# A change to a kernel

A Trainium2 kernel in raw Bass for eight cores. Each change is traced through the code before it is run; then its result is given, and at the end why.

## The inputs

From the reference program:

~~~python
D_MODEL = 1024
BATCH = 8
SEQ = 4096
DEPTH = 1
MIX_WIDTH = D_MODEL
HG_HEADS = 4
HG_DK = 128
HG_DV = 128
HG_KEY_WIDTH = HG_HEADS * HG_DK
HG_VAL_WIDTH = HG_HEADS * HG_DV
HG_CHUNK = 64
ATT_HEADS = 8
ATT_KV_HEADS = 2
ATT_GROUP = ATT_HEADS // ATT_KV_HEADS
ATT_HD = 64
ATT_Q_WIDTH = ATT_HEADS * ATT_HD
ATT_KV_WIDTH = ATT_KV_HEADS * ATT_HD
WINDOW = 128
ATT_BLOCK = 128
HG_COLS = 2 * HG_KEY_WIDTH + 2 * HG_VAL_WIDTH
ATT_COLS = ATT_Q_WIDTH + 2 * ATT_KV_WIDTH
IN_COLS = HG_COLS + ATT_COLS
D_FF = 2816
CONV_W = 3
EPS = 1e-6
def setup_inputs(seed: int = 0) -> dict:
    key = jax.random.key(seed)
    ks = jax.random.split(key, 16)
    f32 = jnp.float32
    nrm = lambda k, shape, s: jax.random.normal(k, shape, f32) * s
    return {
        "x": jax.random.normal(ks[0], (BATCH, SEQ, D_MODEL), f32),
        "norm_mix_w": 1.0 + nrm(ks[1], (DEPTH, D_MODEL), 0.02),
        "w_in": nrm(ks[2], (DEPTH, D_MODEL, IN_COLS), D_MODEL ** -0.5),
        "b_attn": nrm(ks[3], (DEPTH, ATT_COLS), 0.02),
        "lb_logits": nrm(ks[4], (DEPTH + 1, HG_KEY_WIDTH), 0.1),
        "hg_norm_w": 1.0 + nrm(ks[5], (DEPTH, HG_DV), 0.02),
        "sinks": nrm(ks[6], (DEPTH, ATT_HEADS), 0.5),
        "w_out": nrm(ks[7], (DEPTH, MIX_WIDTH, D_MODEL), MIX_WIDTH ** -0.5),
        "norm_ffn_w": 1.0 + nrm(ks[8], (DEPTH, D_MODEL), 0.02),
        "w_gate": nrm(ks[9], (DEPTH, D_MODEL, D_FF), D_MODEL ** -0.5),
        "w_up": nrm(ks[10], (DEPTH, D_MODEL, D_FF), D_MODEL ** -0.5),
        "conv_w": nrm(ks[11], (DEPTH, CONV_W, D_FF), CONV_W ** -0.5),
        "conv_b": nrm(ks[12], (DEPTH, D_FF), 0.02),
        "w_down": nrm(ks[13], (DEPTH, D_FF, D_MODEL), D_FF ** -0.5),
        "final_norm_w": 1.0 + nrm(ks[14], (D_MODEL,), 0.02),
    }
~~~

## The kernel

This version passes the check below. Parts that the changes do not touch are left out, as marked.

~~~python
import os
from contextlib import ExitStack
import numpy as np
import concourse.bass as bass
import concourse.mybir as mybir
from concourse.bass_utils import run_bass_kernel_spmd
F32 = mybir.dt.float32
BF16 = mybir.dt.bfloat16
ALU = mybir.AluOpType
AF = mybir.ActivationFunctionType
P = 128
D = 1024
KC = 8
T = 512
NSUB = 4
SEQ = 4096
DFF = 2816
NFC = 22
INC = 2816
EPS = 1e-6
NW = 11
WSLOT = 2048
C_LBL = 0
C_HGW = 8
C_SINK = 9
C_BQ = 17
C_BK = 21
C_CW = 22
C_CB = 88
C_BV = 110
NCST = 238
def _tiles(specs):
    out, o = [], 0
    for (a, b) in specs:
        out.append((o, a, b))
        o += a * b
    return out
W_IN_FM = [512, 1024, 1536, 0]
W_IN_HI = 2048
W_IN_AKAV = 2560
W_IN_TILES = _tiles([(KC, 256)] * 8 + [(4, 512)] * 2 + [(KC, 256)])
W_OUT_TILES = _tiles([(4, 512)] * 4)
W_GU_TILES = _tiles([(KC, 256)] * 11)
W_DOWN_SPECS = [(nh, fg, 4 if fg < 5 else 2) for nh in range(2) for fg in range(6)]
W_DOWN_TILES = _tiles([(a, 512) for (_, _, a) in W_DOWN_SPECS])
DOWN_TILES = [(4, 0), (4, 4), (4, 8), (4, 12), (4, 16), (2, 20)]
NT = SEQ // T
SC_Q = 128 ** -0.5
N_DOWN = len(W_DOWN_TILES)
N_OUT = len(W_OUT_TILES)
N_GU = 2 * len(W_GU_TILES)
IN_CH = ["g0", "g1", "g2", "g3", "f0", "ak", "f1", "aq0", "f2", "aq1", "f3", "av", "aq2", "aq3",
         "q0", "q1", "q2", "q3", "hi0", "hi1", "hi2", "hi3"]
IN_W = [2, 3, 0, 10, 4, 1, 5, 6, 7, 8, 9]
IN_SEQ = IN_CH[:17] + ["T0"] + IN_CH[17:18] + ["T1"] + IN_CH[18:]
IN_BANKS = [(0, 2, 3, 6, 7)[i % 5] for i in range(14)] + [(0, 3)[i % 2] for i in range(10)]
N_IN = len(IN_CH)
def in_bank(name):
    return IN_BANKS[IN_SEQ.index(name)]
def last_in_bank(bank, end=len(IN_SEQ)):
    had = [IN_SEQ[i] for i in range(end) if IN_BANKS[i] == bank]
    return had[-1] if had else None
def in_tile(name):
    kind, i = name.rstrip("0123"), int(name[-1]) if name[-1].isdigit() else 0
    return {"f": 0, "g": 2, "aq": 4, "q": 6}[kind] + i // 2 if kind in ("f", "g", "aq", "q") else {"hi": 8, "ak": 10, "av": 10}[kind]
def w_base(t):
    return 0 if t == 0 else len(IN_W) + N_OUT + N_GU + (t - 1) * (len(IN_W) + N_DOWN + N_OUT + N_GU)
def w_in_at(t, tile):
    return w_base(t) + IN_W.index(tile)
def w_down_at(t, nh, ti):
    if t + 1 == NT:
        return w_base(NT) + nh * 6 + ti
    return w_base(t + 1) + len(IN_W) + nh * (6 + N_OUT) + ti
def w_out_at(t, i):
    return w_base(t) + len(IN_W) + (6 if t > 0 else 0) + i
def w_gu_at(t, g, up):
    return w_base(t) + len(IN_W) + (N_DOWN if t > 0 else 0) + N_OUT + 2 * g + up
def n_s(t, s):
    return 4 * t + s + 1
def n_in(t, name):
    return N_IN * t + IN_CH.index(name) + 1
def n_c(t, c):
    return NFC * t + c + 1
def n_kv(t, s, ci):
    return 8 * t + 2 * s + ci + 1
def n_u(t, s, kvh):
    return 8 * t + 2 * s + kvh + 1
def n_down(t, nh, pair, ti, si):
    return 48 * t + ((nh * 2 + pair) * 6 + ti) * 2 + si + 1
def n_dend(t, nh, pair, si):
    return n_down(t, nh, pair, 5, si) if (t, nh) != (NT - 1, 1) else n_down(t, nh, pair, 2 + 3 * si, 1)
def n_dadd(t, nh, pair, si):
    return 8 * t + (nh * 2 + pair) * 2 + si + 1
def blocks_of(t, s):
    return [(1, 1)] if t == 0 and s == 0 else [(0, s), (1, 1 + s)]
def input_stage(t):
    def ch(*names):
        for n in names:
            yield ("T", t, int(n[1])) if n[0] == "T" else ("in", t, n)
# ... lines 100 to 112 left out
    yield from ch("q2")
    yield ("sc", t, 1, 0)
    yield ("pv", t, 0, 1)
    yield from ch("T0")
    yield ("aT", t, 0)
    yield from ch("q3")
    yield ("sc", t, 1, 1)
    yield ("pv", t, 1, 0)
    yield from ch("T1", "hi0")
    yield ("sc", t, 2, 0)
    yield ("pv", t, 1, 1)
    yield from ch("hi1")
    yield ("aT", t, 1)
    yield ("sc", t, 2, 1)
    yield ("pv", t, 2, 0)
    yield from ch("hi2")
    yield ("sc", t, 3, 0)
    yield ("pv", t, 2, 1)
    yield from ch("hi3")
    yield ("aT", t, 2)
    yield ("sc", t, 3, 1)
    yield ("pv", t, 3, 0)
def down_groups(t):
    for nh in range(2):
        for pair in range(2):
            if (t, nh) == (NT - 1, 1):
                order = [(ti, si) for si in range(2) for ti in range(6)]
            else:
                order = [(ti, si) for ti in range(6) for si in range(2)]
            for ti, si in order:
                r = [("dn", t, nh, pair, ti, si)]
                if ti == 5:
                    r.append(("da", t, nh, pair, si))
                yield r
def mixer_stage(t):
    groups = down_groups(t - 1) if t > 0 else iter(())
    def dn(n):
        for _ in range(n):
            yield from next(groups, [])
    def at(kind, *which):
        yield (kind, t) + which
# ... lines 154 to 160 left out
    yield from at("kv", 0, 1)
    yield from dn(2)
    yield from at("o", 0)
    yield from dn(1)
    yield from at("one", 0)
    yield from dn(2)
    yield from at("mx", 0)
    yield from at("S", 1)
    yield from at("kv", 1, 0)
    yield from dn(2)
    yield from at("kv", 1, 1)
    yield from dn(1)
    yield from at("op", 0)
    yield from at("o", 1)
    yield from dn(1)
    yield from at("one", 1)
    yield from at("n2q", 0)
    yield from dn(2)
    yield from at("mx", 1)
    yield from at("n2s", 0)
    yield from at("S", 2)
    yield from at("kv", 2, 0)
    yield from dn(2)
    yield from at("n2b", 0)
    yield from at("kv", 2, 1)
    yield from dn(2)
    yield from at("o", 2)
    yield from dn(1)
    yield from at("one", 2)
    yield from dn(2)
    yield from at("mx", 2)
    yield from at("S", 3)
    yield from at("kv", 3, 0)
    yield from dn(2)
    yield from at("op", 1)
    yield from at("kv", 3, 1)
    yield from at("n2q", 1)
    yield from dn(2)
    yield from at("o", 3)
    yield from dn(1)
    yield from at("one", 3)
    yield from at("n2s", 1)
    yield from dn(2)
    yield from at("mx", 3)
    yield from dn(3)
    yield from at("n2b", 1)
    yield from dn(2)
    yield from at("op", 2)
    yield from at("n2q", 2)
    yield from dn(2)
    yield from at("op", 3)
    yield from at("n2s", 2)
    yield from at("n2q", 3)
    yield from dn(2)
    yield from at("n2b", 2)
# ... lines 216 to 220 left out
def ffn_stage(t):
    side = {}
    def put(rnd, *piece):
        side.setdefault(rnd, []).append(piece)
    for s in range(NSUB):
        if t > 0:
            put(2 * s, "fq", t - 1, s)
            put(2 * s + 1, "fs", t - 1, s)
            put(2 * s + 2, "st", t - 1, s)
        if t + 1 < NT:
            put(2 * s + 3, "x", t + 1, s)
            put(3 * s + 8, "n1q", t + 1, s)
            put(3 * s + 9, "n1s", t + 1, s)
            put(3 * s + 11, "n1b", t + 1, s)
# ... lines 235 to 243 left out
def plan():
    for s in range(NSUB + 2):
        if s < NSUB:
            yield ("n1q", 0, s)
        if 1 <= s <= NSUB:
            yield ("n1s", 0, s - 1)
            yield ("n1b", 0, s - 1)
    yield ("masks", 0)
    for t in range(NT):
        yield from input_stage(t)
        yield from mixer_stage(t)
        yield from ffn_stage(t)
    for r in down_groups(NT - 1):
        yield from r
        if r[-1][0] == "da" and r[-1][2] == 1:
            s = 2 * r[-1][3] + r[-1][4]
            yield ("fq", NT - 1, s)
            yield ("fs", NT - 1, s)
            yield ("st", NT - 1, s)
def build_nc():
    nc = bass.Bass("TRN2", target_bir_lowering=False)
    x_d = nc.dram_tensor("x", [SEQ, D], F32, kind="ExternalInput").ap()
    win_d = nc.dram_tensor("w_in", [P, KC * INC], F32, kind="ExternalInput").ap()
    wout_d = nc.dram_tensor("w_out", [P, KC * D], F32, kind="ExternalInput").ap()
    wg_d = nc.dram_tensor("w_gate", [P, KC * DFF], F32, kind="ExternalInput").ap()
    wu_d = nc.dram_tensor("w_up", [P, KC * DFF], F32, kind="ExternalInput").ap()
    wd_d = nc.dram_tensor("w_down", [P, NFC * D], F32, kind="ExternalInput").ap()
    nw_d = nc.dram_tensor("nw3", [P, 3, D], F32, kind="ExternalInput").ap()
    cst_d = nc.dram_tensor("cst", [P, NCST], F32, kind="ExternalInput").ap()
    out_d = nc.dram_tensor("out", [SEQ, D], F32, kind="ExternalOutput").ap()
    scr_cols = KC * INC + KC * D + 2 * KC * DFF + NFC * D
    scr_d = nc.dram_tensor("wscr", [P, scr_cols], BF16, kind="Internal").ap()
    stream = []
    copy_at, copies = {}, 0
    def stream_add(mat, src, tiles, ti):
        nonlocal copies
        o, a, b = tiles[ti]
        first = (mat, ti) not in copy_at
        if first:
            copy_at[mat, ti] = copies
            copies += a * b
        stream.append((src[:, o:o + a * b], a, b, copy_at[mat, ti], first))
# ... lines 286 to 303 left out
    for j, (_, _, _, at, first) in enumerate(stream):
# ... lines 305 to 308 left out
    with ExitStack() as es:
        def sb(name, shape, dt):
            return es.enter_context(nc.sbuf_tensor(name, shape, dt))
        def sem(name):
            return es.enter_context(nc.semaphore(name))
# ... lines 314 to 317 left out
        nw3 = sb("nw3s", [P, 3, D], F32)
# ... lines 319 to 321 left out
        ident = sb("ident", [P, P], BF16)
        ones = sb("ones", [P, P], BF16)
        scanmask = sb("scanmask", [P, T], F32)
        hmask = sb("hmask", [P, 4, P], F32)
        amask = sb("amask", [P, 2, 4, P], BF16)
        shared = sb("shared", [P, 8 * T + 4], F32)
        eb = sb("eb", [P, 4, T], F32)
        qtT = sb("qtT", [P, 4, T], BF16)
        ktT = sb("ktT", [P, 4, T], BF16)
# ... lines 331 to 336 left out
        sTm = [sb(f"sTm{i}", [P, 4, P], BF16) for i in range(2)]
# ... lines 338 to 343 left out
        PT = [sb(f"PT{i}", [P, 2, 512], BF16) for i in range(2)]
        den = sb("den", [P, 8], F32)
        oatt = sb("oatt", [P, 512], BF16)
        mixA = sb("mixA", [P, 4, T], BF16)
        carry = sb("carry", [P, NFC, 2], F32)
        actT = sb("actT", [P, NFC, T], BF16)
        ps_all = es.enter_context(nc.psum_tensor("ps", [P, 8, 512], F32))
        fA = [shared[:, i * T:(i + 1) * T] for i in range(4)]
        fB, fC = ([shared[:, (4 + 2 * n + i) * T:(5 + 2 * n + i) * T] for i in range(2)] for n in range(2))
        vT = shared[:, 0:4 * T].bitcast(BF16).rearrange("p (c t) -> p c t", t=T)
        Gb = [shared[:, 4 * T + i * (T + 2):4 * T + (i + 1) * (T + 2)] for i in range(2)]
        cA = [shared[:, 6 * T + 4 + i * T:6 * T + 4 + (i + 1) * T] for i in range(2)]
        mixH = uT[:, 0:4, :]
        slb = [rs, t1]
        ps = [ps_all[:, i, :] for i in range(8)]
        def psb(i):
            return ps[i].bitcast(BF16).rearrange("p (c t) -> p c t", t=P)
        def heads(ap):
            return ap.rearrange("p (h t) -> p h t", t=P)
        lb, oml = cns[:, 0:4], cns[:, 4:8]
        esink, bq8, tmp4 = cns[:, 12:20], cns[:, 20:24], cns[:, 24:28]
        lnoml, nhalf = cns[:, 28:32], cns[:, 32:33]
        hgw = cst[:, C_HGW:C_HGW + 1]
        bk = cst[:, C_BK:C_BK + 1]
        convw = cst[:, C_CW:C_CW + 66].rearrange("p (c j) -> p c j", j=3)
        convb = cst[:, C_CB:C_CB + NFC]
        bv = cst[:, C_BV:C_BV + 128].rearrange("p (a d) -> p a d", d=64)
        d_cst, d_nw = sem("d_cst"), sem("d_nw")
        d_x = [[sem(f"d_x{b}{s}") for s in range(NSUB)] for b in range(2)]
        d_x0 = [sem(f"d_xf{s}") for s in range(NSUB)]
        d_ol = [sem(f"d_ol{s}") for s in range(NSUB)]
# ... lines 375 to 384 left out
        a_fA, a_fB, a_fC, a_fX, a_eb = sem("a_fA"), sem("a_fB"), sem("a_fC"), sem("a_fX"), sem("a_eb")
        a_gs, a_ktok = sem("a_gs"), sem("a_ktok")
        a_aq, a_vt, a_ak, a_akc = sem("a_aq"), sem("a_vt"), sem("a_ak"), sem("a_akc")
        a_Sbf, a_osq, a_rl, a_rs = sem("a_Sbf"), sem("a_osq"), sem("a_rl"), sem("a_rs")
        a_P, a_mxb, a_G, a_sl = sem("a_P"), sem("a_mxb"), sem("a_G"), sem("a_sl")
        v_c0, v_cst, v_mask = sem("v_c0"), sem("v_cst"), sem("v_mask")
        v_n1, v_n2, v_fin = sem("v_n1"), sem("v_n2"), sem("v_fin")
        v_fC, v_fD, v_fB, v_kt = sem("v_fC"), sem("v_fD"), sem("v_fB"), sem("v_kt")
        v_q, v_va = sem("v_q"), sem("v_va")
        v_sT, v_st, v_S, v_t1, v_mx = sem("v_sT"), sem("v_st"), sem("v_S"), sem("v_t1"), sem("v_mx")
        v_P, v_den, v_rec, v_oa = sem("v_P"), sem("v_den"), sem("v_rec"), sem("v_oa")
        v_down, v_op, v_c1, v_c2, v_act = sem("v_down"), sem("v_op"), sem("v_c1"), sem("v_c2"), sem("v_act")
        g_ms, g_id, g_cst, g_am, g_e1, g_r1 = sem("g_ms"), sem("g_id"), sem("g_cst"), sem("g_am"), sem("g_e1"), sem("g_r1")
        g_e2, g_r2, g_ef, g_rf = sem("g_e2"), sem("g_r2"), sem("g_ef"), sem("g_rf")
        g_h, g_ca, g_va0 = sem("g_h"), sem("g_ca"), sem("g_va0")
        done_with = {}
        for t in range(NT):
            for name in IN_CH:
# ... lines 403 to 412 left out
        def read_out(t, name):
            kind, i = name.rstrip("0123"), int(name[-1]) if name[-1].isdigit() else 3
            if kind == "ak":
                return a_ak, t + 1
            if kind == "T":
                return a_ktok, 2 * t + i + 1
            return {"f": a_fA, "av": v_va, "aq": a_aq, "q": v_q, "g": a_gs, "hi": a_vt}[kind], n_s(t, i)
        def bank_free(t, name):
            i = IN_SEQ.index(name)
            prev = last_in_bank(IN_BANKS[i], i)
            if prev:
                return read_out(t, prev)
            if i == 0 or t == 0:
                return None
            return [None, (a_G, n_c(t - 1, 20)), (v_act, n_c(t - 1, 20)), (a_G, n_c(t - 1, 21)), (v_act, n_c(t - 1, 21))][i]
        def score_bank(kvh):
            return (4, 6)[kvh]
        def pv_bank(kvh):
            return (2, 1)[kvh]
        def gu_banks(c):
            return ((6, 7), (4, 5), (2, 3))[c % 3]
        def casts_until(step):
            kind, t = step[0], step[1]
            if kind == "in":
                return w_in_at(t, in_tile(step[2])) + NW
            if kind == "dn" and t == 0 and step[2] == 0 and step[3] == 1 and step[5] == 0:
                return w_down_at(t, 1, step[4]) + 1
            if kind == "op" and t == 0:
                return w_out_at(t, 0) + NW
            if kind == "gu" and step[2] % 2 == 0:
                return w_gu_at(t, step[2] // 2, 0) + NW
            return 0
        def wtile(j):
            _, a, b, _, _ = stream[j]
            return wsl[j % NW][:, 0:a * b].rearrange("p (a b) -> p a b", b=b)
        def landing(j):
            if stream[j][4]:
                return d_wc[j % NW], 16 * wb_with[j]
            return d_w[j % NW], 16 * (j // NW + 1 - wb_with[j])
        def cols(s):
            return slice(s * P, (s + 1) * P)
        block = es.enter_context(nc.Block())
        @block.tensor
        def _(e):
            landed = set()
            def weights(j):
                if j not in landed:
                    landed.add(j)
                    e.wait_ge(*landing(j))
                return wtile(j)
            def norm_T(src, bank, done):
                pv = psb(bank)
                for c in range(KC):
                    i = e.transpose(out=pv[:, c, :], in_=src[:, c * P:(c + 1) * P], identity=ident[:])
                i.then_inc(done, 1)
            for step in plan():
# ... lines 469 to 636 left out
                elif kind == "gu":
# ... lines 638 to 646 left out
                        if t > 0:
                            e.wait_ge(v_down, n_dadd(t - 1, 1, 1, 1))
                    else:
                        e.wait_ge(a_G, n_c(t, c - 3))
                    for up, bank in ((0, bg), (1, bu)):
                        if c >= 3 and up:
                            e.wait_ge(v_act, n_c(t, c - 3))
# ... lines 654 to 658 left out
        def _(e):
            def square(xin, ub, n, done):
                e.activation(out=ub[:], in_=xin, func=AF.Square, accum_out=stat[:, n:n + 1]).then_inc(done, 1)
# ... lines 662 to 666 left out
            for step in plan():
# ... lines 668 to 684 left out
                elif kind == "in":
                    name = step[2]
                    src = ps[in_bank(name)]
                    ch = name.rstrip("0123")
                    h = int(name[-1]) if name[-1].isdigit() else 0
                    if ch == "f":
                        b = h % 2
                        e.wait_ge(p_in, n_in(t, name))
                        e.activation(out=fA[h], in_=src, func=AF.Exp, scale=-1.0).then_inc(a_fA, 1)
                        if h >= 2:
                            e.wait_ge(v_kt, n_s(t, h - 2))
                        e.wait_ge(a_fA, n_s(t, h))
                        e.activation(out=fB[b], in_=fA[h], func=AF.Ln, bias=1.0).then_inc(a_fB, 1)
                        e.activation(out=fC[b], in_=fA[h], func=AF.Ln, scale=lb[:, h:h + 1], bias=1.0).then_inc(a_fC, 1)
                    elif ch == "g":
                        e.wait_ge(p_in, n_in(t, name))
                        e.activation(out=gsil[:, h, :], in_=src, func=AF.Silu).then_inc(a_gs, 1)
# ... lines 702 to 709 left out
                        e.activation(out=akT[:, P:5 * P], in_=src, func=AF.Identity, bias=bk).then_inc(a_ak, 1)
                elif kind == "fx":
                    h = step[2]
                    b = h % 2
                    e.wait_ge(v_fB, n_s(t, h))
                    e.activation(out=fB[b], in_=fB[b], func=AF.Exp, scale=-1.0, bias=lnoml[:, h:h + 1]).then_inc(a_fX, 1)
                    e.activation(out=eb[:, h, :], in_=eb[:, h, :], func=AF.Exp).then_inc(a_eb, 1)
                elif kind == "T":
                    i = step[2]
# ... lines 719 to 766 left out
                    e.activation(out=vT[:, :, cols(s)], in_=psb(1), func=AF.Copy).then_inc(a_n2, 1)
                elif kind == "cva":
                    c = step[2]
                    e.wait_ge(p_g, n_c(t, c))
                    if c >= 2:
                        e.wait_ge(v_c2, n_c(t, c - 2))
                    e.activation(out=Gb[c % 2][:, 2:T + 2], in_=ps[gu_banks(c)[0]], func=AF.Copy).then_inc(a_G, 1)
                elif kind == "cvb":
                    c = step[2]
                    e.wait_ge(v_c2, n_c(t, c))
                    if c >= 2:
                        e.wait_ge(v_act, n_c(t, c - 2))
                    e.activation(out=slb[c % 2][:], in_=cA[c % 2], func=AF.Silu).then_inc(a_sl, 1)
        @block.vector
        def _(e):
# ... lines 782 to 790 left out
            for step in plan():
# ... lines 792 to 799 left out
                elif kind in ("n1s", "n2s"):
                    s = step[2]
                    if kind == "n1s" and t == 0 and s == 0:
                        e.wait_ge(d_nw, 16)
                    ready, done, nw, n = (g_r1, v_n1, 0, 4 * s + 1) if kind == "n1s" else (g_r2, v_n2, 1, 16 + 4 * s + 1)
                    e.wait_ge(ready, n_s(t, s))
                    e.scalar_tensor_tensor(out=ubf[s % 2][:], in0=xt[xb][:, s, :], scalar=stat[:, n:n + 1], in1=nw3[:, nw, :], op0=ALU.mult, op1=ALU.mult).then_inc(done, 1)
                elif kind == "in":
                    name = step[2]
                    src = ps[in_bank(name)]
                    ch = name.rstrip("0123")
                    h = int(name[-1]) if name[-1].isdigit() else 0
                    if ch == "f":
                        b = h % 2
                        e.wait_ge(a_fC, n_s(t, h))
                        e.tensor_tensor(out=fC[b], in0=fC[b], in1=fB[b], op=ALU.subtract).then_inc(v_fC, 1)
                        e.wait_ge(v_fC, n_s(t, h))
                        e.tensor_tensor_scan(out=eb[:, h, :], data0=scanmask[:], data1=fC[b], initial=0.0, op0=ALU.mult, op1=ALU.add).then_inc(v_fD, 1)
                        e.wait_ge(v_fD, n_s(t, h))
                        e.tensor_tensor(out=fB[b], in0=fB[b], in1=eb[:, h, :], op=ALU.add).then_inc(v_fB, 1)
                    elif ch == "q":
                        e.wait_ge(p_in, n_in(t, name))
                        e.wait_ge(a_eb, n_s(t, h))
# ... lines 823 to 828 left out
                            e.tensor_tensor(out=vaug[:, 1 + s, :, 0:64], in0=src[:, cols(s)].rearrange("p (a d) -> p a d", d=64), in1=bv, op=ALU.add).then_inc(v_va, 1)
                elif kind == "fx":
                    h = step[2]
                    b = h % 2
                    e.wait_ge(a_fX, n_s(t, h))
                    e.tensor_tensor(out=ktT[:, h, :], in0=fA[h], in1=fB[b], op=ALU.mult).then_inc(v_kt, 1)
                elif kind == "sc":
                    s, kvh = step[2:]
                    e.wait_ge(a_P, n_u(t, s, kvh))
# ... lines 838 to 853 left out
                elif kind == "S":
                    s = step[2]
                    e.wait_ge(p_S, n_s(t, s))
                    e.tensor_tensor(out=sTm[s % 2][:], in0=heads(ps[6]), in1=hmask[:], op=ALU.mult).then_inc(v_sT, 1)
                elif kind == "kv":
                    s, ci = step[2:]
                    last = s * P + ci * 64 + 63
# ... lines 861 to 890 left out
                    e.scalar_tensor_tensor(out=xin, in0=xin, scalar=stat[:, 32 + 4 * s + 1:32 + 4 * s + 2], in1=nw3[:, 2, :], op0=ALU.mult, op1=ALU.mult).then_inc(v_fin, 1)
                elif kind == "cvb":
                    c = step[2]
                    G, ca = Gb[c % 2], cA[c % 2]
                    e.wait_ge(g_ca, n_c(t, c))
                    e.scalar_tensor_tensor(out=ca, in0=G[:, 1:T + 1], scalar=convw[:, c, 1:2], in1=ca, op0=ALU.mult, op1=ALU.add).then_inc(v_c1, 1)
                    e.wait_ge(v_c1, n_c(t, c))
                    e.scalar_tensor_tensor(out=ca, in0=G[:, 0:T], scalar=convw[:, c, 0:1], in1=ca, op0=ALU.mult, op1=ALU.add).then_inc(v_c2, 1)
                elif kind == "cvd":
                    c = step[2]
                    e.wait_ge(p_u, n_c(t, c))
# ... lines 902 to 904 left out
        def _(e):
            asked = 0
            def cast(until):
                nonlocal asked
                for j in range(asked, min(until, len(stream))):
                    src, a, b, at, first = stream[j]
                    slot = j % NW
                    if first:
                        if j >= NW:
                            e.wait_ge(*done_with[j - NW])
                            if stream[j - NW][4]:
                                e.wait_ge(d_wb[slot], 16 * wb_with[j - NW])
                        e.dma_start(out=wsl[slot][:, 0:a * b], in_=src).then_inc(d_wc[slot], 16)
                asked = max(asked, min(until, len(stream)))
            def rstd(n, have, e1, r1, count):
                e.wait_ge(have, count)
                e.tensor_scalar(out=stat[:, n + 1:n + 2], in0=stat[:, n:n + 1], scalar1=1.0 / D, scalar2=EPS, op0=ALU.mult, op1=ALU.add).then_inc(e1, 1)
                e.wait_ge(e1, count)
                e.tensor_tensor(out=stat[:, n + 1:n + 2], in0=stat[:, n + 1:n + 2], in1=nhalf, op=ALU.pow).then_inc(r1, 1)
            def x_load(t, s):
                r0 = t * T + s * P
                if t >= 2:
                    e.wait_ge(d_o[t % 2][s], 16 * (t // 2))
                e.dma_start(out=xt[t % 2][:, s, :], in_=x_d[r0:r0 + P, :]).then_inc(d_x[t % 2][s], 16)
            cast(3)
            e.memset(nhalf, -0.5)
            e.memset(ident[:], 1.0).then_inc(g_ms, 1)
            e.wait_ge(g_ms, 1)
            e.affine_select(out=ident[:], in_=ident[:], pattern=[[-1, P]], compare_op=ALU.is_equal, fill=0.0, base=0, channel_multiplier=1).then_inc(g_id, 1)
            cast(NW)
            for step in plan():
                kind, t = step[0], step[1]
                cast(casts_until(step))
                if kind == "masks":
                    e.memset(scanmask[:], 1.0)
                    e.memset(stmp[:], 1.0).then_inc(g_ms, 1)
                    e.memset(hmask[:], 1.0).then_inc(g_ms, 1)
                    e.wait_ge(g_ms, 2)
                    e.affine_select(out=stmp[:], in_=stmp[:], pattern=[[0, 4], [-1, P]], compare_op=ALU.is_ge, fill=0.0, base=-1, channel_multiplier=1).then_inc(g_am, 1)
                    e.wait_ge(g_ms, 3)
                    e.affine_select(out=hmask[:], in_=hmask[:], pattern=[[0, 4], [1, P]], compare_op=ALU.is_ge, fill=0.0, base=0, channel_multiplier=-1).then_inc(g_ms, 1)
                    e.memset(scanmask[:].rearrange("p (c t) -> p c t", t=64)[:, :, 0:1], 0.0)
                    e.memset(ones[:], 1.0)
                    e.wait_ge(v_mask, 1)
                    e.memset(stmp[:], 1.0).then_inc(g_ms, 1)
                    e.wait_ge(g_ms, 5)
                    e.affine_select(out=stmp[:], in_=stmp[:], pattern=[[0, 4], [1, P]], compare_op=ALU.is_ge, fill=0.0, base=0, channel_multiplier=-1).then_inc(g_am, 1)
                    e.memset(hmask[0:64, :, 64:128], 0.0)
                    e.memset(Sst[:], 0.0)
                    e.memset(Sbf[0][:], 0.0)
                    e.memset(carry[:], 0.0)
                    e.memset(akT[:, 0:P], 0.0)
                    e.memset(vaug[:], 1.0).then_inc(g_cst, 1)
                elif kind == "n1q":
# ... lines 959 to 963 left out
                elif kind == "keep":
                    e.wait_ge(p_pv, 8 * t + 8)
                    e.tensor_copy(out=vaug[:, 0], in_=vaug[:, 4]).then_inc(g_va0, 1)
                elif kind == "cva":
                    c = step[2]
                    G, ca = Gb[c % 2], cA[c % 2]
                    if c >= 2:
                        e.wait_ge(v_c2, n_c(t, c - 2))
                    e.tensor_copy(out=G[:, 0:2], in_=carry[:, c, :]).then_inc(g_h, 1)
                    e.wait_ge(a_G, n_c(t, c))
                    e.wait_ge(g_h, n_c(t, c))
                    e.tensor_copy(out=carry[:, c, :], in_=G[:, T:T + 2])
                    if c >= 2:
                        e.wait_ge(a_sl, n_c(t, c - 2))
                    e.tensor_scalar(out=ca, in0=G[:, 2:T + 2], scalar1=convw[:, c, 2:3], scalar2=convb[:, c:c + 1], op0=ALU.mult, op1=ALU.add).then_inc(g_ca, 1)
                elif kind == "st" and t < NT - 1:
                    s = step[2]
                    r0 = t * T + s * P
# ... lines 982 to 986 left out
        def _(e):
            e.dma_start(out=xt[0][:, 0, :], in_=x_d[0:P, :]).then_inc(d_x0[0], 16)
            e.dma_start(out=cst[:], in_=cst_d).then_inc(d_cst, 16)
            e.dma_start(out=nw3[:], in_=nw_d).then_inc(d_nw, 16)
            for s in range(1, NSUB):
                e.dma_start(out=xt[0][:, s, :], in_=x_d[s * P:(s + 1) * P, :]).then_inc(d_x0[s], 16)
            for j, (_, a, b, at, first) in enumerate(stream):
                slot = j % NW
                tile, copy = wsl[slot][:, 0:a * b], scr_d[:, at:at + a * b]
                if first:
                    e.wait_ge(*landing(j))
                    e.dma_start(out=copy, in_=tile).then_inc(d_wb[slot], 16)
                else:
                    e.wait_ge(*done_with[j - NW])
                    if stream[j - NW][4]:
                        e.wait_ge(d_wb[slot], 16 * wb_with[j - NW])
                    by = copied_by[at]
                    e.wait_ge(d_wb[by % NW], 16 * wb_with[by])
                    e.dma_start(out=tile, in_=copy).then_inc(d_w[slot], 16)
            for s in range(NSUB):
                r0 = (NT - 1) * T + s * P
                e.wait_ge(v_fin, n_s(NT - 1, s))
                e.dma_start(out=out_d[r0:r0 + P, :], in_=xt[(NT - 1) % 2][:, s, :]).then_inc(d_ol[s], 16)
            for s in range(NSUB):
                e.wait_ge(d_o[0][s], 16 * (NT // 2))
                e.wait_ge(d_o[1][s], 16 * (NT // 2 - 1))
                e.wait_ge(d_ol[s], 16)
# ... lines 1014 to 1030 left out
    shared = {
        "w_in": np.concatenate([w_in_r[:, :, c0 + hh * 256:c0 + (hh + 1) * 256].reshape(P, -1) for c0 in W_IN_FM for hh in range(2)]
                               + [w_in_r[:, kh * 4:(kh + 1) * 4, W_IN_HI:W_IN_HI + 512].reshape(P, -1) for kh in range(2)]
                               + [w_in_r[:, :, W_IN_AKAV:W_IN_AKAV + 256].reshape(P, -1)], 1),
        "w_out": np.concatenate([w_out_r[:, kh * 4:(kh + 1) * 4, nh * 512:(nh + 1) * 512].reshape(P, -1) for nh in range(2) for kh in range(2)], 1),
        "w_gate": np.concatenate([w_gate_r[:, :, g * 256:(g + 1) * 256].reshape(P, -1) for g in range(11)], 1),
# ... lines 1037 to 1039 left out
    shared = {k: np.ascontiguousarray(v) for k, v in shared.items()}
    nw3 = np.stack([np.asarray(norm_mix_w, f)[0], np.asarray(norm_ffn_w, f)[0], np.asarray(final_norm_w, f)], 0)
# ... lines 1042 to 1058 left out
def kernel(x, norm_mix_w, w_in, b_attn, lb_logits, hg_norm_w, sinks, w_out,
           norm_ffn_w, w_gate, w_up, conv_w, conv_b, w_down, final_norm_w):
    x = np.asarray(x, np.float32)
    B = x.shape[0]
    shared = prep_inputs(x, norm_mix_w, w_in, b_attn, lb_logits, hg_norm_w, sinks, w_out,
                         norm_ffn_w, w_gate, w_up, conv_w, conv_b, w_down, final_norm_w)
# ... lines 1065 to 1073 left out
~~~

## The check

Each version is built for the chip and then run in the instruction-level simulator with its race detector on. The run must end, and the outputs must be finite and agree with the reference within bounds. A version can fail by a data race, a semaphore race, a deadlock, NaN or inf, wrong values, a read of memory that it has not written, or a refusal by the build. The simulator fills memory that was never written with NaN and refuses most reads of bytes that still belong to an earlier tile.

## Change 1, to the kernel above

~~~diff
--- before.py
+++ after.py
@@ -113,24 +113,23 @@
     yield from ch("q2")
     yield ("sc", t, 1, 0)
     yield ("pv", t, 0, 1)
-    yield from ch("T0")
+    yield from ch("T0", "q3")
+    yield ("sc", t, 1, 1)
     yield ("aT", t, 0)
-    yield from ch("q3")
-    yield ("sc", t, 1, 1)
     yield ("pv", t, 1, 0)
     yield from ch("T1", "hi0")
     yield ("sc", t, 2, 0)
     yield ("pv", t, 1, 1)
     yield from ch("hi1")
+    yield ("sc", t, 2, 1)
     yield ("aT", t, 1)
-    yield ("sc", t, 2, 1)
     yield ("pv", t, 2, 0)
     yield from ch("hi2")
     yield ("sc", t, 3, 0)
     yield ("pv", t, 2, 1)
     yield from ch("hi3")
+    yield ("sc", t, 3, 1)
     yield ("aT", t, 2)
-    yield ("sc", t, 3, 1)
     yield ("pv", t, 3, 0)
 def down_groups(t):
     for nh in range(2):
@@ -161,55 +160,54 @@
     yield from at("kv", 0, 1)
     yield from dn(2)
     yield from at("o", 0)
-    yield from dn(1)
+    yield from dn(2)
     yield from at("one", 0)
     yield from dn(2)
-    yield from at("mx", 0)
     yield from at("S", 1)
     yield from at("kv", 1, 0)
+    yield from at("mx", 0)
     yield from dn(2)
     yield from at("kv", 1, 1)
+    yield from at("o", 1)
     yield from dn(1)
     yield from at("op", 0)
-    yield from at("o", 1)
-    yield from dn(1)
     yield from at("one", 1)
     yield from at("n2q", 0)
     yield from dn(2)
-    yield from at("mx", 1)
-    yield from at("n2s", 0)
     yield from at("S", 2)
     yield from at("kv", 2, 0)
+    yield from at("mx", 1)
+    yield from dn(2)
+    yield from at("n2s", 0)
+    yield from at("kv", 2, 1)
+    yield from dn(2)
+    yield from at("o", 2)
     yield from dn(2)
     yield from at("n2b", 0)
-    yield from at("kv", 2, 1)
-    yield from dn(2)
-    yield from at("o", 2)
-    yield from dn(1)
     yield from at("one", 2)
     yield from dn(2)
-    yield from at("mx", 2)
     yield from at("S", 3)
     yield from at("kv", 3, 0)
-    yield from dn(2)
+    yield from at("mx", 2)
+    yield from dn(1)
     yield from at("op", 1)
     yield from at("kv", 3, 1)
     yield from at("n2q", 1)
-    yield from dn(2)
     yield from at("o", 3)
+    yield from dn(2)
+    yield from at("one", 3)
     yield from dn(1)
-    yield from at("one", 3)
     yield from at("n2s", 1)
     yield from dn(2)
     yield from at("mx", 3)
-    yield from dn(3)
+    yield from dn(2)
     yield from at("n2b", 1)
     yield from dn(2)
     yield from at("op", 2)
     yield from at("n2q", 2)
-    yield from dn(2)
+    yield from dn(3)
+    yield from at("n2s", 2)
     yield from at("op", 3)
-    yield from at("n2s", 2)
     yield from at("n2q", 3)
     yield from dn(2)
     yield from at("n2b", 2)
@@ -228,7 +226,7 @@
             put(2 * s + 1, "fs", t - 1, s)
             put(2 * s + 2, "st", t - 1, s)
         if t + 1 < NT:
-            put(2 * s + 3, "x", t + 1, s)
+            put(2 * s + 5, "x", t + 1, s)
             put(3 * s + 8, "n1q", t + 1, s)
             put(3 * s + 9, "n1s", t + 1, s)
             put(3 * s + 11, "n1b", t + 1, s)
@@ -322,9 +320,9 @@
         ident = sb("ident", [P, P], BF16)
         ones = sb("ones", [P, P], BF16)
         scanmask = sb("scanmask", [P, T], F32)
-        hmask = sb("hmask", [P, 4, P], F32)
+        hmask = sb("hmask", [P, P], F32)
         amask = sb("amask", [P, 2, 4, P], BF16)
-        shared = sb("shared", [P, 8 * T + 4], F32)
+        shared = sb("shared", [P, 8 * T], F32)
         eb = sb("eb", [P, 4, T], F32)
         qtT = sb("qtT", [P, 4, T], BF16)
         ktT = sb("ktT", [P, 4, T], BF16)
@@ -346,13 +344,12 @@
         oatt = sb("oatt", [P, 512], BF16)
         mixA = sb("mixA", [P, 4, T], BF16)
         carry = sb("carry", [P, NFC, 2], F32)
+        bnd = sb("bnd", [P, 3, NFC], F32)
         actT = sb("actT", [P, NFC, T], BF16)
         ps_all = es.enter_context(nc.psum_tensor("ps", [P, 8, 512], F32))
-        fA = [shared[:, i * T:(i + 1) * T] for i in range(4)]
-        fB, fC = ([shared[:, (4 + 2 * n + i) * T:(5 + 2 * n + i) * T] for i in range(2)] for n in range(2))
+        fA, fB = ([shared[:, (4 * n + i) * T:(4 * n + i + 1) * T] for i in range(4)] for n in range(2))
         vT = shared[:, 0:4 * T].bitcast(BF16).rearrange("p (c t) -> p c t", t=T)
-        Gb = [shared[:, 4 * T + i * (T + 2):4 * T + (i + 1) * (T + 2)] for i in range(2)]
-        cA = [shared[:, 6 * T + 4 + i * T:6 * T + 4 + (i + 1) * T] for i in range(2)]
+        cA = [shared[:, (4 + i) * T:(5 + i) * T] for i in range(2)]
         mixH = uT[:, 0:4, :]
         slb = [rs, t1]
         ps = [ps_all[:, i, :] for i in range(8)]
@@ -368,7 +365,7 @@
         convw = cst[:, C_CW:C_CW + 66].rearrange("p (c j) -> p c j", j=3)
         convb = cst[:, C_CB:C_CB + NFC]
         bv = cst[:, C_BV:C_BV + 128].rearrange("p (a d) -> p a d", d=64)
-        d_cst, d_nw = sem("d_cst"), sem("d_nw")
+        d_cst, d_nw, d_nw2 = sem("d_cst"), sem("d_nw"), sem("d_nw2")
         d_x = [[sem(f"d_x{b}{s}") for s in range(NSUB)] for b in range(2)]
         d_x0 = [sem(f"d_xf{s}") for s in range(NSUB)]
         d_ol = [sem(f"d_ol{s}") for s in range(NSUB)]
@@ -386,17 +383,17 @@
         a_gs, a_ktok = sem("a_gs"), sem("a_ktok")
         a_aq, a_vt, a_ak, a_akc = sem("a_aq"), sem("a_vt"), sem("a_ak"), sem("a_akc")
         a_Sbf, a_osq, a_rl, a_rs = sem("a_Sbf"), sem("a_osq"), sem("a_rl"), sem("a_rs")
-        a_P, a_mxb, a_G, a_sl = sem("a_P"), sem("a_mxb"), sem("a_G"), sem("a_sl")
+        a_P, a_mxb, a_cy, a_sl = sem("a_P"), sem("a_mxb"), sem("a_cy"), sem("a_sl")
         v_c0, v_cst, v_mask = sem("v_c0"), sem("v_cst"), sem("v_mask")
         v_n1, v_n2, v_fin = sem("v_n1"), sem("v_n2"), sem("v_fin")
         v_fC, v_fD, v_fB, v_kt = sem("v_fC"), sem("v_fD"), sem("v_fB"), sem("v_kt")
         v_q, v_va = sem("v_q"), sem("v_va")
         v_sT, v_st, v_S, v_t1, v_mx = sem("v_sT"), sem("v_st"), sem("v_S"), sem("v_t1"), sem("v_mx")
         v_P, v_den, v_rec, v_oa = sem("v_P"), sem("v_den"), sem("v_rec"), sem("v_oa")
-        v_down, v_op, v_c1, v_c2, v_act = sem("v_down"), sem("v_op"), sem("v_c1"), sem("v_c2"), sem("v_act")
+        v_down, v_op, v_c1, v_c2, v_bd, v_act = sem("v_down"), sem("v_op"), sem("v_c1"), sem("v_c2"), sem("v_bd"), sem("v_act")
         g_ms, g_id, g_cst, g_am, g_e1, g_r1 = sem("g_ms"), sem("g_id"), sem("g_cst"), sem("g_am"), sem("g_e1"), sem("g_r1")
         g_e2, g_r2, g_ef, g_rf = sem("g_e2"), sem("g_r2"), sem("g_ef"), sem("g_rf")
-        g_h, g_ca, g_va0 = sem("g_h"), sem("g_ca"), sem("g_va0")
+        g_va0, g_b1, g_b2 = sem("g_va0"), sem("g_b1"), sem("g_b2")
         done_with = {}
         for t in range(NT):
             for name in IN_CH:
@@ -424,7 +421,7 @@
                 return read_out(t, prev)
             if i == 0 or t == 0:
                 return None
-            return [None, (a_G, n_c(t - 1, 20)), (v_act, n_c(t - 1, 20)), (a_G, n_c(t - 1, 21)), (v_act, n_c(t - 1, 21))][i]
+            return [None, (a_sl, n_c(t - 1, 20)), (v_act, n_c(t - 1, 20)), (a_sl, n_c(t - 1, 21)), (v_act, n_c(t - 1, 21))][i]
         def score_bank(kvh):
             return (4, 6)[kvh]
         def pv_bank(kvh):
@@ -433,6 +430,8 @@
             return ((6, 7), (4, 5), (2, 3))[c % 3]
         def casts_until(step):
             kind, t = step[0], step[1]
+            if kind == "n1q" and t == 0:
+                return (2, 3, 5, 7)[step[2]]
             if kind == "in":
                 return w_in_at(t, in_tile(step[2])) + NW
             if kind == "dn" and t == 0 and step[2] == 0 and step[3] == 1 and step[5] == 0:
@@ -647,7 +646,7 @@
                         if t > 0:
                             e.wait_ge(v_down, n_dadd(t - 1, 1, 1, 1))
                     else:
-                        e.wait_ge(a_G, n_c(t, c - 3))
+                        e.wait_ge(v_c2, n_c(t, c - 3))
                     for up, bank in ((0, bg), (1, bu)):
                         if c >= 3 and up:
                             e.wait_ge(v_act, n_c(t, c - 3))
@@ -688,14 +687,11 @@
                     ch = name.rstrip("0123")
                     h = int(name[-1]) if name[-1].isdigit() else 0
                     if ch == "f":
-                        b = h % 2
                         e.wait_ge(p_in, n_in(t, name))
                         e.activation(out=fA[h], in_=src, func=AF.Exp, scale=-1.0).then_inc(a_fA, 1)
-                        if h >= 2:
-                            e.wait_ge(v_kt, n_s(t, h - 2))
                         e.wait_ge(a_fA, n_s(t, h))
-                        e.activation(out=fB[b], in_=fA[h], func=AF.Ln, bias=1.0).then_inc(a_fB, 1)
-                        e.activation(out=fC[b], in_=fA[h], func=AF.Ln, scale=lb[:, h:h + 1], bias=1.0).then_inc(a_fC, 1)
+                        e.activation(out=fB[h], in_=fA[h], func=AF.Ln, bias=1.0).then_inc(a_fB, 1)
+                        e.activation(out=eb[:, h, :], in_=fA[h], func=AF.Ln, scale=lb[:, h:h + 1], bias=1.0).then_inc(a_fC, 1)
                     elif ch == "g":
                         e.wait_ge(p_in, n_in(t, name))
                         e.activation(out=gsil[:, h, :], in_=src, func=AF.Silu).then_inc(a_gs, 1)
@@ -710,9 +706,8 @@
                         e.activation(out=akT[:, P:5 * P], in_=src, func=AF.Identity, bias=bk).then_inc(a_ak, 1)
                 elif kind == "fx":
                     h = step[2]
-                    b = h % 2
                     e.wait_ge(v_fB, n_s(t, h))
-                    e.activation(out=fB[b], in_=fB[b], func=AF.Exp, scale=-1.0, bias=lnoml[:, h:h + 1]).then_inc(a_fX, 1)
+                    e.activation(out=fB[h], in_=fB[h], func=AF.Exp, scale=-1.0, bias=lnoml[:, h:h + 1]).then_inc(a_fX, 1)
                     e.activation(out=eb[:, h, :], in_=eb[:, h, :], func=AF.Exp).then_inc(a_eb, 1)
                 elif kind == "T":
                     i = step[2]
@@ -767,13 +762,17 @@
                     e.activation(out=vT[:, :, cols(s)], in_=psb(1), func=AF.Copy).then_inc(a_n2, 1)
                 elif kind == "cva":
                     c = step[2]
+                    src = ps[gu_banks(c)[0]]
                     e.wait_ge(p_g, n_c(t, c))
                     if c >= 2:
-                        e.wait_ge(v_c2, n_c(t, c - 2))
-                    e.activation(out=Gb[c % 2][:, 2:T + 2], in_=ps[gu_banks(c)[0]], func=AF.Copy).then_inc(a_G, 1)
+                        e.wait_ge(a_sl, n_c(t, c - 2))
+                    e.activation(out=cA[c % 2], in_=src, func=AF.Identity, scale=convw[:, c, 2:3], bias=convb[:, c:c + 1])
+                    if c == 0 and t > 0:
+                        e.wait_ge(g_b2, t)
+                    e.activation(out=carry[:, c, :], in_=src[:, T - 2:T], func=AF.Copy).then_inc(a_cy, 1)
                 elif kind == "cvb":
                     c = step[2]
-                    e.wait_ge(v_c2, n_c(t, c))
+                    e.wait_ge(v_bd, n_c(t, c))
                     if c >= 2:
                         e.wait_ge(v_act, n_c(t, c - 2))
                     e.activation(out=slb[c % 2][:], in_=cA[c % 2], func=AF.Silu).then_inc(a_sl, 1)
@@ -801,6 +800,8 @@
                     s = step[2]
                     if kind == "n1s" and t == 0 and s == 0:
                         e.wait_ge(d_nw, 16)
+                    if kind == "n2s" and t == 0 and s == 0:
+                        e.wait_ge(d_nw2, 16)
                     ready, done, nw, n = (g_r1, v_n1, 0, 4 * s + 1) if kind == "n1s" else (g_r2, v_n2, 1, 16 + 4 * s + 1)
                     e.wait_ge(ready, n_s(t, s))
                     e.scalar_tensor_tensor(out=ubf[s % 2][:], in0=xt[xb][:, s, :], scalar=stat[:, n:n + 1], in1=nw3[:, nw, :], op0=ALU.mult, op1=ALU.mult).then_inc(done, 1)
@@ -810,13 +811,12 @@
                     ch = name.rstrip("0123")
                     h = int(name[-1]) if name[-1].isdigit() else 0
                     if ch == "f":
-                        b = h % 2
                         e.wait_ge(a_fC, n_s(t, h))
-                        e.tensor_tensor(out=fC[b], in0=fC[b], in1=fB[b], op=ALU.subtract).then_inc(v_fC, 1)
+                        e.tensor_tensor(out=eb[:, h, :], in0=eb[:, h, :], in1=fB[h], op=ALU.subtract).then_inc(v_fC, 1)
                         e.wait_ge(v_fC, n_s(t, h))
-                        e.tensor_tensor_scan(out=eb[:, h, :], data0=scanmask[:], data1=fC[b], initial=0.0, op0=ALU.mult, op1=ALU.add).then_inc(v_fD, 1)
+                        e.tensor_tensor_scan(out=eb[:, h, :], data0=scanmask[:], data1=eb[:, h, :], initial=0.0, op0=ALU.mult, op1=ALU.add).then_inc(v_fD, 1)
                         e.wait_ge(v_fD, n_s(t, h))
-                        e.tensor_tensor(out=fB[b], in0=fB[b], in1=eb[:, h, :], op=ALU.add).then_inc(v_fB, 1)
+                        e.tensor_tensor(out=fB[h], in0=fB[h], in1=eb[:, h, :], op=ALU.add).then_inc(v_fB, 1)
                     elif ch == "q":
                         e.wait_ge(p_in, n_in(t, name))
                         e.wait_ge(a_eb, n_s(t, h))
@@ -829,9 +829,8 @@
                             e.tensor_tensor(out=vaug[:, 1 + s, :, 0:64], in0=src[:, cols(s)].rearrange("p (a d) -> p a d", d=64), in1=bv, op=ALU.add).then_inc(v_va, 1)
                 elif kind == "fx":
                     h = step[2]
-                    b = h % 2
                     e.wait_ge(a_fX, n_s(t, h))
-                    e.tensor_tensor(out=ktT[:, h, :], in0=fA[h], in1=fB[b], op=ALU.mult).then_inc(v_kt, 1)
+                    e.tensor_tensor(out=ktT[:, h, :], in0=fA[h], in1=fB[h], op=ALU.mult).then_inc(v_kt, 1)
                 elif kind == "sc":
                     s, kvh = step[2:]
                     e.wait_ge(a_P, n_u(t, s, kvh))
@@ -854,7 +853,7 @@
                 elif kind == "S":
                     s = step[2]
                     e.wait_ge(p_S, n_s(t, s))
-                    e.tensor_tensor(out=sTm[s % 2][:], in0=heads(ps[6]), in1=hmask[:], op=ALU.mult).then_inc(v_sT, 1)
+                    e.tensor_tensor(out=sTm[s % 2][:], in0=heads(ps[6]), in1=hmask[:].unsqueeze(1).to_broadcast([P, 4, P]), op=ALU.mult).then_inc(v_sT, 1)
                 elif kind == "kv":
                     s, ci = step[2:]
                     last = s * P + ci * 64 + 63
@@ -891,11 +890,14 @@
                     e.scalar_tensor_tensor(out=xin, in0=xin, scalar=stat[:, 32 + 4 * s + 1:32 + 4 * s + 2], in1=nw3[:, 2, :], op0=ALU.mult, op1=ALU.mult).then_inc(v_fin, 1)
                 elif kind == "cvb":
                     c = step[2]
-                    G, ca = Gb[c % 2], cA[c % 2]
-                    e.wait_ge(g_ca, n_c(t, c))
-                    e.scalar_tensor_tensor(out=ca, in0=G[:, 1:T + 1], scalar=convw[:, c, 1:2], in1=ca, op0=ALU.mult, op1=ALU.add).then_inc(v_c1, 1)
+                    src, ca = ps[gu_banks(c)[0]], cA[c % 2]
+                    e.wait_ge(a_cy, n_c(t, c))
+                    e.scalar_tensor_tensor(out=ca[:, 1:T], in0=src[:, 0:T - 1], scalar=convw[:, c, 1:2], in1=ca[:, 1:T], op0=ALU.mult, op1=ALU.add).then_inc(v_c1, 1)
                     e.wait_ge(v_c1, n_c(t, c))
-                    e.scalar_tensor_tensor(out=ca, in0=G[:, 0:T], scalar=convw[:, c, 0:1], in1=ca, op0=ALU.mult, op1=ALU.add).then_inc(v_c2, 1)
+                    e.scalar_tensor_tensor(out=ca[:, 2:T], in0=src[:, 0:T - 2], scalar=convw[:, c, 0:1], in1=ca[:, 2:T], op0=ALU.mult, op1=ALU.add).then_inc(v_c2, 1)
+                    if c == 0 and t > 0:
+                        e.wait_ge(g_b2, t)
+                    e.tensor_tensor(out=ca[:, 0:2], in0=ca[:, 0:2], in1=bnd[:, 1:3, c], op=ALU.add).then_inc(v_bd, 1)
                 elif kind == "cvd":
                     c = step[2]
                     e.wait_ge(p_u, n_c(t, c))
@@ -926,33 +928,33 @@
                 if t >= 2:
                     e.wait_ge(d_o[t % 2][s], 16 * (t // 2))
                 e.dma_start(out=xt[t % 2][:, s, :], in_=x_d[r0:r0 + P, :]).then_inc(d_x[t % 2][s], 16)
-            cast(3)
+            cast(1)
             e.memset(nhalf, -0.5)
             e.memset(ident[:], 1.0).then_inc(g_ms, 1)
             e.wait_ge(g_ms, 1)
             e.affine_select(out=ident[:], in_=ident[:], pattern=[[-1, P]], compare_op=ALU.is_equal, fill=0.0, base=0, channel_multiplier=1).then_inc(g_id, 1)
-            cast(NW)
             for step in plan():
                 kind, t = step[0], step[1]
                 cast(casts_until(step))
                 if kind == "masks":
+                    cast(NW)
                     e.memset(scanmask[:], 1.0)
                     e.memset(stmp[:], 1.0).then_inc(g_ms, 1)
                     e.memset(hmask[:], 1.0).then_inc(g_ms, 1)
                     e.wait_ge(g_ms, 2)
                     e.affine_select(out=stmp[:], in_=stmp[:], pattern=[[0, 4], [-1, P]], compare_op=ALU.is_ge, fill=0.0, base=-1, channel_multiplier=1).then_inc(g_am, 1)
                     e.wait_ge(g_ms, 3)
-                    e.affine_select(out=hmask[:], in_=hmask[:], pattern=[[0, 4], [1, P]], compare_op=ALU.is_ge, fill=0.0, base=0, channel_multiplier=-1).then_inc(g_ms, 1)
+                    e.affine_select(out=hmask[:], in_=hmask[:], pattern=[[1, P]], compare_op=ALU.is_ge, fill=0.0, base=0, channel_multiplier=-1).then_inc(g_ms, 1)
                     e.memset(scanmask[:].rearrange("p (c t) -> p c t", t=64)[:, :, 0:1], 0.0)
                     e.memset(ones[:], 1.0)
                     e.wait_ge(v_mask, 1)
                     e.memset(stmp[:], 1.0).then_inc(g_ms, 1)
                     e.wait_ge(g_ms, 5)
                     e.affine_select(out=stmp[:], in_=stmp[:], pattern=[[0, 4], [1, P]], compare_op=ALU.is_ge, fill=0.0, base=0, channel_multiplier=-1).then_inc(g_am, 1)
-                    e.memset(hmask[0:64, :, 64:128], 0.0)
+                    e.memset(hmask[0:64, 64:128], 0.0)
                     e.memset(Sst[:], 0.0)
                     e.memset(Sbf[0][:], 0.0)
-                    e.memset(carry[:], 0.0)
+                    e.memset(bnd[:], 0.0)
                     e.memset(akT[:, 0:P], 0.0)
                     e.memset(vaug[:], 1.0).then_inc(g_cst, 1)
                 elif kind == "n1q":
@@ -964,18 +966,14 @@
                 elif kind == "keep":
                     e.wait_ge(p_pv, 8 * t + 8)
                     e.tensor_copy(out=vaug[:, 0], in_=vaug[:, 4]).then_inc(g_va0, 1)
-                elif kind == "cva":
-                    c = step[2]
-                    G, ca = Gb[c % 2], cA[c % 2]
-                    if c >= 2:
-                        e.wait_ge(v_c2, n_c(t, c - 2))
-                    e.tensor_copy(out=G[:, 0:2], in_=carry[:, c, :]).then_inc(g_h, 1)
-                    e.wait_ge(a_G, n_c(t, c))
-                    e.wait_ge(g_h, n_c(t, c))
-                    e.tensor_copy(out=carry[:, c, :], in_=G[:, T:T + 2])
-                    if c >= 2:
-                        e.wait_ge(a_sl, n_c(t, c - 2))
-                    e.tensor_scalar(out=ca, in0=G[:, 2:T + 2], scalar1=convw[:, c, 2:3], scalar2=convb[:, c:c + 1], op0=ALU.mult, op1=ALU.add).then_inc(g_ca, 1)
+                    if t > 0:
+                        e.wait_ge(v_bd, n_c(t - 1, NFC - 1))
+                        e.wait_ge(a_cy, n_c(t - 1, NFC - 1))
+                        e.tensor_tensor(out=bnd[:, 0, :], in0=carry[:, :, 0], in1=convw[:, :, 0], op=ALU.mult).then_inc(g_b1, 1)
+                        e.tensor_tensor(out=bnd[:, 1, :], in0=carry[:, :, 1], in1=convw[:, :, 1], op=ALU.mult).then_inc(g_b1, 1)
+                        e.tensor_tensor(out=bnd[:, 2, :], in0=carry[:, :, 1], in1=convw[:, :, 0], op=ALU.mult)
+                        e.wait_ge(g_b1, 2 * t)
+                        e.tensor_tensor(out=bnd[:, 1, :], in0=bnd[:, 1, :], in1=bnd[:, 0, :], op=ALU.add).then_inc(g_b2, 1)
                 elif kind == "st" and t < NT - 1:
                     s = step[2]
                     r0 = t * T + s * P
@@ -987,11 +985,13 @@
         def _(e):
             e.dma_start(out=xt[0][:, 0, :], in_=x_d[0:P, :]).then_inc(d_x0[0], 16)
             e.dma_start(out=cst[:], in_=cst_d).then_inc(d_cst, 16)
-            e.dma_start(out=nw3[:], in_=nw_d).then_inc(d_nw, 16)
+            e.dma_start(out=nw3[:, 0, :], in_=nw_d[:, 0, :]).then_inc(d_nw, 16)
             for s in range(1, NSUB):
                 e.dma_start(out=xt[0][:, s, :], in_=x_d[s * P:(s + 1) * P, :]).then_inc(d_x0[s], 16)
             for j, (_, a, b, at, first) in enumerate(stream):
                 slot = j % NW
+                if j == 4:
+                    e.dma_start(out=nw3[:, 1:3, :], in_=nw_d[:, 1:3, :]).then_inc(d_nw2, 16)
                 tile, copy = wsl[slot][:, 0:a * b], scr_d[:, at:at + a * b]
                 if first:
                     e.wait_ge(*landing(j))
~~~

### Trace

1. The hunks, in order.
   - input_stage: `sc(s,1)` moves ahead of `aT(s-1)` for s = 1, 2, 3.
   - mixer_stage: `mx`, `o`, `n2s`, `n2b` and `op` move, and the `dn` counts change.
   - ffn_stage: `x` goes from round 2s+3 to 2s+5.
   - Buffers: `hmask` becomes [P, P], `shared` becomes 8T wide, `bnd` [P,3,22] is new. `fB` gets four slots, `fC` and `Gb` go, `cA` is at 4T and 5T.
   - Semaphores: `d_nw2`, `a_cy`, `v_bd`, `g_b1`, `g_b2` are added; `a_G`, `g_h`, `g_ca` go. `bank_free` and the PE gate wait change.
   - Casts at start: `cast(1)`, then 2, 3, 5, 7, then `cast(NW)` in masks.
   - ACT: `fB[h]`, Ln into `eb`; the convolution's first tap moves from Pool to ACT, with a carry copy.
   - DVE: in-place scan on `eb`, broadcast `hmask`, taps read from PSUM, boundary add.
   - Pool: boundary products in `keep`.
   - Sync: `nw3` is loaded in two parts.

2. Space. `hmask` shrinks by 1536 bytes per partition, `shared` by 16; `bnd` adds 264. The total falls. `fB[3]` covers 7T to 8T, exactly the end of `shared`.

3. Convolution arithmetic. The old form gave ca[i] = G[i+2]w2 + b + G[i+1]w1 + G[i]w0. The new one gives src·w2 + b over T, adds src[0:T-1]·w1 to ca[1:T] and src[0:T-2]·w0 to ca[2:T]. Missing are carry1·w1 + carry0·w0 at column 0 and carry1·w0 at column 1. `bnd[:,1]` = carry1·w1 + carry0·w0 and `bnd[:,2]` = carry1·w0, added to `ca[:, 0:2]`. Carry is `src[:, T - 2:T]`. All terms match. At t=0 `bnd` is the memset zero.

4. `cA` ordering. Does DVE see the Identity result, which has no increment? ACT issues Identity, then the carry copy with `a_cy`; DVE waits `a_cy`. The Trainium skill (ScalarE/VectorE queues in its PSUM page) calls these queues strict FIFO, so the later activation's completion stands behind the earlier one. DVE's c1 writes ca[1:T], and `e.wait_ge(v_c1, n_c(t, c))` precedes both c2 and the add, which reads ca[1]. The add and c2 touch disjoint columns. `v_bd` comes after c2 on the same in-order engine, and ACT's Silu waits `v_bd`.

5. Reuse of `cA`. For c=2, ACT waits `a_sl` n_c(t,0); Silu of c=0 itself waited `v_bd`, so both DVE writers and the reader are finished. The wait is by ACT on ACT's own increment, so `cvb(c-2)` must precede `cva(c)` in the plan. Those plan lines are left out (ffn_stage). Nothing printed contradicts the order.

6. PSUM gate banks. Readers are now ACT twice, then DVE twice after `a_cy`. PE waits `v_c2` n_c(t,c-3): for c=3, bank 6, the last DVE read of c=0 is done, and the ACT reads precede it. The up bank still waits `v_act`. At the next tile `bank_free` index 1 is bank 2 (c=20, 20%3=2) and index 3 is bank 6 (c=21); `a_sl` for those follows `v_bd`, hence `v_c2`. Bank 4's last gate is c=19, read by DVE before c=21's reads; PE reaches `a_sl` 21 at the fourth input chunk, and the attention scores need later chunks (aq, ak). No two engines share a bank unordered.

7. Operand rules. ACT takes pointer scale and bias [P,1] from `cst`. DVE's `scalar_tensor_tensor` has one PSUM tensor (`src`) and one SBUF tensor, within the skill's limit of one PSUM input. Pool's products use only SBUF: carry (step 2), convw (step 3), `bnd`. `hmask` broadcast is a zero step on a read.

8. Carry and `bnd` across tiles. At tile t=1, `keep` waits `v_bd` and `a_cy` at n_c(0,21) = 22, so all DVE reads of `bnd` and all carry writes are done. Two `g_b1` increments meet `2 * t` = 2; the third product needs no wait for its write. The fourth raises `g_b2` to 1. ACT at c=0 waits `g_b2` ≥ 1 before overwriting carry, DVE before reading `bnd`. At t=7: `g_b1` 14, `g_b2` 7. Could a skipped final `keep` leave 7 unreachable? The yield of `keep` is among the left-out mixer or input lines; no printed condition skips it. The third product reads carry before the fourth op on each Pool core, and full completion of the fourth covers all cores.

9. First reads at t=0. `carry` lost its memset; its first reader is `keep` at t=1, after all 22 columns were written. `bnd` is cleared before the `vaug` memset that carries `g_cst`. DVE writes into `vaug` and updates zeroed state long before `cvb`; its exact wait on `g_cst` is left out, yet it must cover the earlier `bnd` memset as it does `Sst`.

10. Gate path. ACT writes `fB[h]` and `eb[:,h]`, signals `a_fC`; DVE subtracts, waits `v_fC`, scans in place, waits `v_fD`, adds into `fB[h]`. The scan's output and `data1` are the same pattern, each element read before its own write. The dropped `v_kt` wait guarded the two-slot `fB`; four slots make it idle. Is ACT's new write to `eb` ordered after tile t-1's DVE `kv` reads? They come before `mx(3)` on the same in-order engine, and from there `op(3)`, n2, gu, `p_g`, Silu `a_sl` 21 follow, which PE waits before f0 reaches ACT through `p_in`. The same chain protects `fB[0]`, `fB[1]` against old `cA`, and `cA` against `ktT` reads.

11. Plan moves. The `dn` changes are +1, -1, +1, -1, then 2 and 1 rearranged, -1, +1: net zero, so 48 groups still run. `sc(1,1)` follows `pv(0,1)`, so a two-deep PT is free, and `aT(0)` still precedes `pv(1,0)`, which refills `oatt`. `mx(0)` still precedes `o(1)` and `op(0)`. `n2b(0)` precedes `n2q(2)`, and `n2b(1)` precedes `n2q(3)`, so the junk square into `ubf` stays clear. `n2s(2)` before `op(3)` needs only `op(2)`. `S(1)` and `kv(1,0)` ahead of `mx(0)` could deadlock only through a bank wait in left-out PE lines; `S` itself uses bank 6.

12. Loads. `x(t+1,s)` at round 2s+5 comes after `st` at 2s+2 and before `n1q` at 3s+8 (s=3: 11 against 17). Startup: sync's j=4 `nw3` load follows copies 0 to 3, whose casts come with n1q steps 0 to 2 (counts 2, 3, 5). None of these waits on `d_nw2`; DVE takes `d_nw2` only at n2s. Row 2 is read later on the same DVE stream.

13. Masks. `g_ms` runs 1 (ident), 2, 3, 4, 5 as before; the `hmask` corner memset follows the wait for 5, which includes the affine_select's increment. The DVE broadcast of one [P,P] mask equals four copies.

14. Weighing. No certain fault follows from printed lines. The riskiest new access is DVE's read of the gate bank in c2, closed by PE's `e.wait_ge(v_c2, n_c(t, c - 3))`. Residual doubt lies in a deadlock through left-out plan order or bank waits. The forecast is that the version passes.

Verdict before the run: it passes the check (chance of passing: 79 in 100).

### Result

The version passed the check. It also gave the right result on a Trainium2 chip.

## Why change 1 passed

A near version failed with a data race:

~~~text
PsumBankConflict: PSUM bank conflict (core 0): DVE READ(ps) and the earlier Activation READ(ps) both use PSUM bank 6, partitions 0-31, and nothing orders them: the earlier instruction is Activation instruction #89 and engine DVE is only synchronized with Activation instructions through #88.
Prior Instruction I-10732 : ACT Activation out=[dt.float32@carry_set:[[44, 128], [1, 2]]] in=[dt.float32@ps_set+3582:[[4096, 128], [1, 2]], 0, 1, 0] func=ActivationFunctionType.Copy  update:S[a_cy]++1
[cut]
~~~

From that version to this one:

~~~diff
--- before.py
+++ after.py
@@ -384,5 +384,5 @@
         a_aq, a_vt, a_ak, a_akc = sem("a_aq"), sem("a_vt"), sem("a_ak"), sem("a_akc")
         a_Sbf, a_osq, a_rl, a_rs = sem("a_Sbf"), sem("a_osq"), sem("a_rl"), sem("a_rs")
-        a_P, a_mxb, a_ca, a_cy, a_sl = sem("a_P"), sem("a_mxb"), sem("a_ca"), sem("a_cy"), sem("a_sl")
+        a_P, a_mxb, a_cy, a_sl = sem("a_P"), sem("a_mxb"), sem("a_cy"), sem("a_sl")
         v_c0, v_cst, v_mask = sem("v_c0"), sem("v_cst"), sem("v_mask")
         v_n1, v_n2, v_fin = sem("v_n1"), sem("v_n2"), sem("v_fin")
@@ -648,5 +648,4 @@
                     else:
                         e.wait_ge(v_c2, n_c(t, c - 3))
-                        e.wait_ge(a_cy, n_c(t, c - 3))
                     for up, bank in ((0, bg), (1, bu)):
                         if c >= 3 and up:
@@ -768,5 +767,5 @@
                     if c >= 2:
                         e.wait_ge(a_sl, n_c(t, c - 2))
-                    e.activation(out=cA[c % 2], in_=src, func=AF.Identity, scale=convw[:, c, 2:3], bias=convb[:, c:c + 1]).then_inc(a_ca, 1)
+                    e.activation(out=cA[c % 2], in_=src, func=AF.Identity, scale=convw[:, c, 2:3], bias=convb[:, c:c + 1])
                     if c == 0 and t > 0:
                         e.wait_ge(g_b2, t)
@@ -893,5 +892,5 @@
                     c = step[2]
                     src, ca = ps[gu_banks(c)[0]], cA[c % 2]
-                    e.wait_ge(a_ca, n_c(t, c))
+                    e.wait_ge(a_cy, n_c(t, c))
                     e.scalar_tensor_tensor(out=ca[:, 1:T], in0=src[:, 0:T - 1], scalar=convw[:, c, 1:2], in1=ca[:, 1:T], op0=ALU.mult, op1=ALU.add).then_inc(v_c1, 1)
                     e.wait_ge(v_c1, n_c(t, c))
~~~

Moving the convolution's first tap to ScalarE leaves three instructions per chunk `c` that read a gate bank before DVE's c2: the `Identity`, the carry copy of `src[:, T - 2:T]`, and DVE's c1. The easiest break is c1 starting while the carry copy still reads the same bank. `e.wait_ge(a_cy, n_c(t, c))` prevents this: `a_cy` is raised by the carry copy, the later of the two activations, so both ACT reads are over before DVE reads.

The near version waited on `a_ca`, raised by the `Identity`. Its message names Activation #89, which updates `S[a_cy]` and reads `ps_set+3582` = 6 × 512 + 510, the last two columns of bank 6, while DVE was synchronized only through #88, likely the `Identity`. `carry_set` without offset points to c = 0; the DVE read is likely c1.

Two reads do count: the Trainium skill's PSUM page says two different engines on one bank and quadrant collide, ScalarE-read with VectorE-read included, even on disjoint columns. The message applies the same rule.

The swap also makes the near version's PE wait on `a_cy` unnecessary: `e.wait_ge(v_c2, n_c(t, c - 3))` now implies the carry copy is over.

The trace in hindsight. Steps 4 and 6 decided it: DVE waits `a_cy`, so ACT's two reads of the bank precede DVE's. Step 14 instead called the c2 read the riskiest and cited PE's `v_c2` wait; the near version broke at DVE's wait.

Step 5, "both DVE writers": `cA` has three, c1, c2 and the boundary add. Step 11, "needs only `op(2)`": DVE's n2s(2) waits `g_r2`, which needs n2q(2); the plan yields that earlier. Step 12, "whose casts come with n1q steps 0 to 2": cast 0 comes from `cast(1)` before the loop.

Steps 5, 8, 9 and 11 leaned on left-out lines: cva/cvb order, `keep`, the `g_cst` wait, PE bank waits. The passes settle those doubts for this version, the in-place scan of step 10 included.

To carry over. When an elementwise step is moved so that ScalarE and VectorE both read one PSUM bank, check that the wait covers the other engine's last access to that bank, reads included, not only the one that produces the data.
